# Two modulated layers: Hyena and attention mixer, then product-key expert lookup

A Trainium2 kernel in Tile, and a series of changes to it. Each change is traced through the code, then its result is given.

The kernel keeps the activations `x` in SBUF, transposed to 128 partitions by 8 blocks by 512 tokens, and runs two layers of a mixer followed by a product-key expert stage. Startup computes the first modulation values and the first layer's filters; later modulation, filter and routing work is written as generators, which `pull` and `next` interleave with the weight matmuls at trace time. Weights stream through `load_next` and `prep_next`, which split each block into a high and a low part, and `mm3` makes three matmuls of the parts. Every PSUM tile comes from one pool with tag `b` and eight one-bank slots. Dependencies follow from the traced order of reads and writes of each tile, and a slot returns once all accesses of its tile are done.

## The inputs

The reference program's inputs, by name, type and shape:

~~~text
x_prompt: float32 [1, 256, 1024]
x_sample: float32 [1, 256, 1024]
c_prompt: float32 [1, 1024]
c_sample: float32 [1, 1024]
w_mod: float32 [2, 1024, 6144]
b_mod: float32 [2, 6144]
g_norm1: float32 [2, 1024]
g_norm2: float32 [2, 1024]
w_in: float32 [2, 1024, 4352]
conv_w: float32 [2, 3, 1536]
conv_b: float32 [2, 1536]
f_w1: float32 [2, 33, 64]
f_b1: float32 [2, 64]
f_freq: float32 [2, 64]
f_w2: float32 [2, 64, 64]
f_b2: float32 [2, 64]
f_w3: float32 [2, 64, 2048]
f_bias: float32 [2, 2, 512]
q_gain: float32 [2, 64]
k_gain: float32 [2, 64]
sink: float32 [2, 8]
w_pa: float32 [2, 512, 1024]
w_pb: float32 [2, 512, 1024]
w_out: float32 [2, 1024, 1024]
peer_wq: float32 [2, 1024, 2048]
peer_k1: float32 [2, 128, 128]
peer_k2: float32 [2, 128, 128]
peer_u: float32 [2, 16384, 1024]
peer_v: float32 [2, 16384, 1024]
~~~

## The kernel

This version passes the check below. Parts that the changes do not touch are left out, as marked.

~~~python
import math
from contextlib import ExitStack
import numpy as np
import concourse.bass as bass
import concourse.tile as tile
from concourse import mybir
from concourse._compat import with_exitstack
import concourse._compat as _compat
def _warn_once_fixed(msg, *args, **kwargs):
    pass
_compat.warn_once_per_call_stack = _warn_once_fixed
_compat.log.warn_once_per_call_stack = _warn_once_fixed
F32 = mybir.dt.float32
F32R = mybir.dt.float32r
BF16 = mybir.dt.bfloat16
RIGHT = 'right'
F16 = mybir.dt.float16
U32 = mybir.dt.uint32
AF = mybir.ActivationFunctionType
OP = mybir.AluOpType
AX = mybir.AxisListType
PSUM = bass.MemoryType.PSUM
DRAM = bass.MemoryType.DRAM
L = 2
T = 512
TS = 256
NT = 4
TD = 384
ND = TD // 16
VG = 8
NC = 64
CAND = ((0, 0, 1, 16), (16, 1, 4, 8), (40, 4, 8, 4), (56, 8, 16, 1))
GSCALE = 32768.0
GU = 128
R0 = 104
GEND = 101
GT_RATE = 2.0
D = 1024
KD = 8
HYW = 512
NH = 8
TOPK = 16
EPS = 1e-6
MAGIC = 12582912.0
# ... lines 45 to 48 left out
PI_LO = 3.1415925
NEG = -1.0e30
NEG_TOP = -3.0e38
N_IN = 35
# ... lines 53 to 55 left out
def trunk(ctx, tc, xT, cT, c_rows, w_mod0, w_modT, cols, w_in, f_w1, f_w2, f_w3, w_pab, w_out, w_q, k12, u_tab, v_tab, u_rows,
          c_mat, c_zt, c_dec, c_dft, c_idft, c_rope, c_mask, yT):
    nc = tc.nc
    E = ctx.enter_context
    pers = E(tc.tile_pool(name="pers", bufs=1))
    wp = E(tc.tile_pool(name="wp", bufs=2))
    ps = E(tc.tile_pool(name="ps", bufs=8, space=PSUM))
    dp = E(tc.tile_pool(name="dp", bufs=1, space=DRAM))
    v_rows = v_tab.rearrange("l c p n -> (l c p) n")
    def pool(**kw):
        return tc.tile_pool(reuse_waits="tile", **kw)
    def bank(shape, name="b"):
        return ps.tile(shape, F32, name=name, tag="b")
    def split(h, lo, src):
        nc.scalar.copy(h, src)
        return nc.vector.tensor_sub(lo, src, h.bitcast(F32))
    V_ORDER = list(range(R0, 128)) + list(range(R0))
# ... lines 73 to 86 left out
    LOADS, PREPS = 3, 2
    def load_next():
        src, l, i, n = order[st["load"]]
        r = wp.tile([128, 1024], F32, name="wraw", bufs=LOADS + 1)
        raw[st["load"]] = r
        nc.sync.dma_start(r, src[l, i])
        st["load"] += 1
    def prep_next():
        j = st["prep"]
        src, l, i, n = order[j]
        while st["load"] < min(len(order), j + LOADS + 1):
            load_next()
        wh = wp.tile([128, 1024], F32R, name="wh", bufs=PREPS + 1)
        wl = wp.tile([128, 1024], F32R, name="wl", bufs=PREPS + 1)
        st["last"] = split(wh, wl, raw.pop(j)).ins
        ready[j] = (wh, wl)
        st["prep"] += 1
    def weight(src, l, i):
        j = st["use"]
        assert order[j][0].tensor.name == src.tensor.name and order[j][1:3] == (l, i), (order[j], i)
        while st["prep"] < min(len(order), j + PREPS + 1):
            prep_next()
        st["use"] += 1
        return ready.pop(j)
    def mm3(out, a, b, first, last):
        nc.tensor.matmul(out, lhsT=a[0], rhs=b[1], start=first, stop=False)
        nc.tensor.matmul(out, lhsT=a[0], rhs=b[0], start=False, stop=False)
        nc.tensor.matmul(out, lhsT=a[1], rhs=b[0], start=False, stop=last)
    def mm3_chunk(out, w, rhs, k0=0, k1=KD, n=T):
        for k in range(k0, k1):
            mm3(out, (w[0][:, k * 128:(k + 1) * 128], w[1][:, k * 128:(k + 1) * 128]),
                (rhs[0][:, k - k0, :n], rhs[1][:, k - k0, :n]), k == k0, k == k1 - 1)
    def rsqrt(pool, out, src, scale, name):
        shape = list(src.shape)
        m = pool.tile(shape, F32, name=name + "m")
        nc.vector.tensor_scalar(m, src, scale, EPS, op0=OP.mult, op1=OP.add)
        s = pool.tile(shape, F32, name=name + "s")
        nc.scalar.activation(s, m, AF.Sqrt)
        nc.vector.reciprocal(out, s)
        nc.vector.tensor_mul(s, out, out)
        nc.vector.tensor_mul(s, s, m)
        nc.vector.tensor_scalar(s, s, -0.5, 1.5, op0=OP.mult, op1=OP.add)
        nc.vector.tensor_mul(out, out, s)
    def run_all(gen):
        for _ in gen:
            pass
    def pull(gen, budget):
        while gen is not None and budget > 0:
            c = next(gen, None)
            if c is None:
                return None
            budget -= c
        return gen
    x = pers.tile([128, KD, T], F32, name="x")
    col = [pers.tile([128, N_COLS], F32, name=f"col{l}") for l in range(L)]
    mats = pers.tile([128, 388], F32, name="mats")
# ... lines 143 to 145 left out
    iota2 = pers.tile([128, 128, 2], F16, name="iota2")
    hH = pers.tile([128, KD, T], F32R, name="hH")
    hL = pers.tile([128, KD, T], F32R, name="hL")
    modc = [pers.tile([128, 48, 2], F32, name=f"modc{l}") for l in range(L)]
    gain = [pers.tile([128, 2, KD, 2], F32, name=f"gain{l}") for l in range(L)]
    flt_d = [[dp.tile([128, 4, HYW], F32, name=f"flt_d{l}{o}") for o in range(2)] for l in range(L)]
    a_d = [dp.tile([128 // VG, 128, VG, TD], F32, name=f"a_d{l}") for l in range(L)]
    g_d = [dp.tile([ND, 128, 128, 16], F32, name=f"g_d{l}") for l in range(L)]
    def mod_finish(l, lo, hi):
        m = modc[l][:, lo:hi, :]
        nc.vector.tensor_add(m, m, col[l][:, C_BMOD + lo:C_BMOD + hi, None].to_broadcast([128, hi - lo, 2]))
        for part, (sc0, g0) in enumerate(((8, C_G1), (32, C_G2))):
            if lo <= sc0 < hi:
                nc.vector.scalar_tensor_tensor(gain[l][:, part], modc[l][:, sc0:sc0 + 8, :], 1.0,
                                               col[l][:, g0:g0 + 8, None].to_broadcast([128, 8, 2]),
                                               op0=OP.add, op1=OP.mult)
    def modulation(todo, mp, cb, bufs):
        ws = {}
        def fetch(n):
            if n < len(todo):
                w = mp.tile([128, 1024], F32, name="mraw", bufs=bufs)
                nc.sync.dma_start(w, w_modT[todo[n][0], todo[n][1]])
                ws[n] = w
        for n in range(bufs - 1):
            fetch(n)
        for n, (l, j) in enumerate(todo):
            fetch(n + bufs - 1)
            w = ws.pop(n)
            for s in range(2):
                junk = mp.tile([128, 1024], BF16, name="junk")
                nc.vector.scalar_tensor_tensor(junk, w, 1.0, cb[:, s, :], op0=OP.mult, op1=OP.mult,
                                               accum_out=modc[l][:, j, s:s + 1])
            if j % 8 == 7:
                mod_finish(l, j - 7, j + 1)
            yield 1
    def load_cb(pool):
        cb = pool.tile([128, 2, D], F32, name="cb")
        nc.sync.dma_start(cb, c_rows[None].to_broadcast([128, 2, D]))
        nc.scalar.activation(cb, cb, AF.Silu)
        return cb
    def sine(pool, out, p, b, f):
        a = pool.tile([64, TS], F32, name="sa")
        nc.vector.tensor_scalar(a, p, b, f, op0=OP.add, op1=OP.mult)
        k = pool.tile([64, TS], F32, name="sk")
        nc.vector.tensor_scalar(k, a, INV2PI, MAGIC, op0=OP.mult, op1=OP.add)
        nc.vector.tensor_scalar(k, k, -MAGIC, None, op0=OP.add)
        for c in (PI2_A, PI2_B, PI2_C):
            nc.vector.scalar_tensor_tensor(a, k, -c, a, op0=OP.mult, op1=OP.add)
        nc.vector.tensor_scalar(a, a, PI_LO, -PI_LO, op0=OP.min, op1=OP.max)
        nc.scalar.activation(out, a, AF.Sin)
    def filter_inputs(l, fp):
        t = dict(zt=fp.tile([64, TS], F32, name="zt"), w12=fp.tile([64, 2, 64], F32, name="w12"),
                 w3=fp.tile([64, 4, HYW], F32, name="w3"), dec=fp.tile([128, 2, HYW], F32, name="dec"),
                 dft=fp.tile([128, 2, 512], F32, name="dftf"))
        nc.sync.dma_start(t["zt"], c_zt)
        nc.sync.dma_start(t["w12"][:, 0, :], f_w1[l])
        nc.sync.dma_start(t["w12"][:, 1, :], f_w2[l])
        nc.sync.dma_start(t["w3"], f_w3[l].rearrange("k (j n) -> k j n", j=4))
        nc.sync.dma_start(t["dec"], c_dec)
        nc.sync.dma_start(t["dft"], c_dft)
        return t
    def filters(l, fp, t):
        w12, w3, dec, dft = t["w12"], t["w3"], t["dec"], t["dft"]
        p = bank([64, TS], "fmlp")
        nc.tensor.matmul(p, lhsT=w12[:, 0, :], rhs=t["zt"], start=True, stop=True)
        a1 = fp.tile([64, TS], F32, name="a1")
        sine(fp, a1, p, col[l][0:64, C_FB1:C_FB1 + 1], col[l][0:64, C_FF:C_FF + 1])
        yield 1
        p = bank([64, TS], "fmlp2")
        nc.tensor.matmul(p, lhsT=w12[:, 1, :], rhs=a1, start=True, stop=True)
        a2 = fp.tile([64, TS], F32, name="a2")
        sine(fp, a2, p, col[l][0:64, C_FB2:C_FB2 + 1], col[l][0:64, C_FF:C_FF + 1])
        yield 1
        es = []
        for o in range(2):
            e = fp.tile([128, 2, 2, HYW], F32, name="e", bufs=2)
            for t in range(2):
                hd = []
                for d in range(2):
                    p = bank([128, HYW], "fh")
                    nc.tensor.matmul(p, lhsT=a2[:, t * 128:(t + 1) * 128], rhs=w3[:, 2 * o + d, :],
                                     start=True, stop=True)
                    h = fp.tile([128, HYW], F32, name=f"h{d}")
                    nc.vector.tensor_mul(h, p, dec[:, t, :])
                    if d == 1 and t == 0:
                        nc.vector.memset(h[0:1, :], 0.0)
                    hd.append(h)
                for s, op in enumerate((OP.add, OP.subtract)):
                    nc.vector.tensor_tensor(e[:, t, s, :], hd[0], hd[1], op=op)
                yield 1
            es.append(e)
        yield "dft"
        for o, e in enumerate(es):
            for s in range(2):
                fs = fp.tile([128, 2, HYW], F32, name="fst", bufs=2)
                for f in range(2):
                    p = bank([128, HYW], "fd")
                    c0 = s * 256 + f * 128
                    for t in range(2):
                        nc.tensor.matmul(p, lhsT=dft[:, t, c0:c0 + 128], rhs=e[:, t, s, :],
                                         start=t == 0, stop=t == 1)
                    nc.scalar.copy(fs[:, f, :], p)
                    yield 1
                nc.scalar.dma_start(flt_d[l][o][:, 2 * s:2 * s + 2, :], fs)
    def norm(l, part, hq=None, filler=None):
        with pool(name=f"nm{l}{part}", bufs=1) as np_:
            pt = [bank([128, 2], "ss") for _ in range(NT)]
            for k in range(KD):
                sq = np_.tile([128, T], F32, name="sq", bufs=3)
                nc.scalar.activation(sq, x[:, k, :], AF.Square)
                for t in range(NT):
                    nc.tensor.matmul(pt[t], lhsT=sq[:, t * 128:(t + 1) * 128], rhs=ones,
                                     start=k == 0, stop=k == KD - 1)
            ssum = np_.tile([128, NT], F32, name="ssum")
            for t in range(NT):
                nc.vector.tensor_copy(ssum[:, t:t + 1], pt[t][:, 0:1])
            r = np_.tile([128, NT], F32, name="r")
            rsqrt(np_, r, ssum, 1.0 / D, "r")
            rb = bank([128, T], "rb")
            for t in range(NT):
                nc.tensor.transpose(rb[:, t * 128:(t + 1) * 128], r[:, t:t + 1].to_broadcast([128, 128]), ident)
            sh = (0, 24)[part]
            for k in range(KD):
                t1 = np_.tile([128, T], F32, name="t1", bufs=3)
                half = [(slice(s * TS, (s + 1) * TS), modc[l][:, sh + k, s:s + 1], gain[l][:, part, k, s:s + 1])
                        for s in range(2)]
                for c, B, A in half:
                    nc.vector.scalar_tensor_tensor(t1[:, c], x[:, k, c], A, rb[:, c], op0=OP.mult, op1=OP.mult)
                for c, B, A in half:
                    nc.scalar.activation(hH[:, k, c], t1[:, c], AF.Identity, bias=B)
                if hq is not None:
                    nc.scalar.activation(hq[:, k, :], t1[:, TD:], AF.Identity, bias=half[1][1])
                for c, B, A in half:
                    nc.vector.scalar_tensor_tensor(hL[:, k, c], t1[:, c], B, hH[:, k, c].bitcast(F32),
                                                   op0=OP.add, op1=OP.subtract)
                filler = pull(filler, 2)
            run_all(filler or [])
    def row_copy(hrow, hq):
        for q in range(2):
            p = bank([128, 4, 128], "hn")
            for k in range(4):
                nc.tensor.transpose(p[:, k, :], hq[:, 4 * q + k, :], ident)
            nc.scalar.copy(hrow[:, q * 512:(q + 1) * 512], p.rearrange("p a b -> p (a b)"))
    def mixer(l, fx):
        with ExitStack() as mx:
            yp = mx.enter_context(pool(name=f"yp{l}", bufs=1))
            hy = yp.tile([128, 12, T], F32, name="hy")
            yb = yp.tile([128, 4, T], F32, name="yb")
            cb = load_cb(yp)
            dft = yp.tile([128, 2, 512], F32, name="dft")
            nc.sync.dma_start(dft, c_dft)
            idft = yp.tile([128, 4, TS], F32, name="idft")
            nc.sync.dma_start(idft, c_idft)
            F = yp.tile([128, 4, HYW], F32, name="F")
            md = modulation([(l, j) for j in range(16, 48)] + [(l + 1, j) for j in range(16) if l + 1 < L], yp, cb, 2)
            def proj(i):
                p = bank([128, T], "zin")
                mm3_chunk(p, weight(w_in, l, i), (hH, hL))
                return p
            def conv(i):
                p = proj(7 + i).rearrange("p (s t) -> p s t", s=2)
                o = hy[:, i, :].rearrange("p (s t) -> p s t", s=2)
                cw = [col[l][:, C_CW + 12 * j + i:C_CW + 12 * j + i + 1] for j in range(3)]
                nc.scalar.activation(o, p, AF.Identity, bias=col[l][:, C_CB + i:C_CB + i + 1], scale=cw[1])
                nc.vector.scalar_tensor_tensor(o[:, :, 1:], p[:, :, :TS - 1], cw[0], o[:, :, 1:],
                                               op0=OP.mult, op1=OP.add)
                nc.vector.scalar_tensor_tensor(o[:, :, :TS - 1], p[:, :, 1:], cw[2], o[:, :, :TS - 1],
                                               op0=OP.mult, op1=OP.add)
# ... lines 314 to 322 left out
            sx = ExitStack()
            sp = sx.enter_context(pool(name=f"sp{l}", bufs=4))
            sgs = {}
            def gate(i):
                sgs[i] = []
                for j in range(2):
                    p = proj(19 + 2 * i + j)
                    s = sp.tile([128, T], F32, name=f"sg{j}")
                    nc.scalar.activation(s, p, AF.Sigmoid)
                    sgs[i].append(s)
            with pool(name=f"hp{l}", bufs=1) as hp:
                for n, _ in enumerate(hyena(l, hp, hy, dft, idft, F)):
                    if n in (2, 5, 8):
                        gate(n // 3)
                    md = pull(md, 1)
            m = hy[:, 4:12, :]
            with sx, pool(name=f"mg{l}", bufs=1) as mp:
                yaH, yaL, ybH, ybL = (mp.tile([128, 4, T], F32R, name=f"y{i}") for i in range(4))
# ... lines 341 to 343 left out
                for i in range(4):
                    split(yaH[:, i, :], yaL[:, i, :], hy[:, i, :])
                for i in range(KD):
                    w = weight(w_pab, l, i)
                    sg = sgs.pop(i)
                    for j, y in ((1, (ybH, ybL)), (0, (yaH, yaL))):
                        p = bank([128, T], "pab")
                        mm3_chunk(p, w, y, 4 * j, 4 * j + 4)
                        nc.vector.tensor_mul(sg[j], sg[j], p)
                    nc.vector.tensor_add(m[:, i, :], sg[0], sg[1])
                    if i + 4 < KD:
                        gate(i + 4)
                    md = pull(md, 2)
            fl = None
            if l + 1 < L:
                fp = fx.enter_context(pool(name=f"flt{l + 1}", bufs=1, side=RIGHT))
                fl = filters(l + 1, fp, filter_inputs(l + 1, fp))
            for i in range(KD):
                split(hH[:, i, :], hL[:, i, :], m[:, i, :])
            for i in range(KD):
                p = bank([128, T], "out")
                mm3_chunk(p, weight(w_out, l, i), (hH, hL))
                residual(l, 16, i, p, 0, T)
                md = pull(md, 2)
                if fl is not None and i < 6:
                    next(fl)
            run_all(md or [])
            if fl is not None:
                assert next(fl) == "dft"
            return fl
    def residual(l, at, i, p, t0, t1):
        for s in range(2):
            a, b = max(t0, s * TS), min(t1, (s + 1) * TS)
            if a < b:
                nc.vector.scalar_tensor_tensor(x[:, i, a:b], p[:, a - t0:b - t0], modc[l][:, at + i, s:s + 1],
                                               x[:, i, a:b], op0=OP.mult, op1=OP.add)
    def attention(l, ap, proj, yb):
        rope = ap.tile([128, 2, TS], F32, name="rope")
        nc.sync.dma_start(rope, c_rope)
        mask = ap.tile([128, 2, TS], F32, name="mask")
        nc.sync.dma_start(mask, c_mask)
        cosb = rope[:, 0:1, :].to_broadcast([128, 2, TS])
        sinb = rope[:, 1:2, :].to_broadcast([128, 2, TS])
        qk = ap.tile([128, 6, T], F32, name="qk")
        pss = bank([128, NT, 6, 2], "qss")
        for n, i in enumerate((4, 5, 0, 1, 2, 3)):
            p = proj(n)
            sq = ap.tile([128, T], F32, name="qsq", bufs=2)
            nc.scalar.activation(sq, p, AF.Square)
            g = C_QG if i < 4 else C_KG
            nc.vector.tensor_scalar(qk[:, i, :], p, col[l][:, g:g + 1], None, op0=OP.mult)
            for t in range(NT):
                nc.tensor.matmul(pss[:, t, i, :], lhsT=sq[:, t * 128:(t + 1) * 128], rhs=halves,
                                 start=True, stop=True)
        p = proj(6)
        vT = ap.tile([128, T], F32, name="vT")
        nc.scalar.copy(vT, p)
        r = ap.tile([128, NT, 6, 2], F32, name="rq")
        rsqrt(ap, r, pss, 1.0 / 64, "rq")
        rq8 = ap.tile([128, NT, 4, 2], F32, name="rq8")
        nc.vector.tensor_scalar(rq8, r[:, :, 0:4, :], 0.125, None, op0=OP.mult)
        yield 1
        for i in (4, 5, 0, 1, 2, 3):
# ... lines 407 to 414 left out
            rs = ap.tile([128, 2, TS], F32, name="rs", bufs=2)
# ... lines 416 to 424 left out
        vt = ap.tile([128, NT, 128], F32, name="vt")
        nc.scalar.copy(vt, p)
        sink = col[l][:, C_SINK:C_SINK + NH]
        def soft(t):
            s0 = (t // 2) * TS
            s = ap.tile([128, NH, TS], F32, name="s", bufs=2)
# ... lines 431 to 441 left out
            m = ap.tile([128, NH], F32, name="m", bufs=2)
            nc.vector.tensor_reduce(m, s, axis=AX.X, op=OP.max)
            nc.vector.tensor_max(m, m, sink)
            es = ap.tile([128, NH], F32, name="es", bufs=2)
# ... lines 446 to 448 left out
            z = ap.tile([128, NH], F32, name="z", bufs=2)
# ... lines 450 to 455 left out
        def values(t, s):
            po = bank([128, 4, 128], "o")
            pts = []
            def pv(c, pt):
                for j in range(2):
                    for k in range(2):
                        kv = (c // 2) * 64
                        nc.tensor.matmul(po[j * 64:(j + 1) * 64, c, :],
                                         lhsT=vt[:, (t // 2) * 2 + k, kv:kv + 64], rhs=pt[:, j, k, :],
                                         start=k == 0, stop=k == 1)
            for c in range(4):
# ... lines 467 to 470 left out
                pt = ap.tile([128, 2, 2, 128], F32, name="pt", bufs=2)
# ... lines 472 to 477 left out
        S = {0: soft(0)}
# ... lines 479 to 485 left out
    def hyena(l, hp, hy, dft, idft, F):
        def spectrum(o, s):
            u = hp.tile([128, 2, HYW], F32, name="u", bufs=2)
# ... lines 489 to 494 left out
            Y = {}
            for f in range(2):
                U = []
# ... lines 498 to 503 left out
                for j in range(2):
                    a = hp.tile([128, HYW], F32, name="y", bufs=8)
                    b = hp.tile([128, HYW], F32, name="yb", bufs=2)
# ... lines 507 to 511 left out
        def inverse(o, s, Y):
            tc_ = slice(s * TS, (s + 1) * TS)
            for c in range(0, 4, 2):
# ... lines 515 to 520 left out
                cy = hp.tile([128, 2, TS], F32, name="cy", bufs=2)
# ... lines 522 to 526 left out
        for o in range(2):
# ... lines 528 to 533 left out
            Y = []
# ... lines 535 to 540 left out
    def top16(src, scr, v, ix):
        nc.vector.max(out=v[:, 0:8], in_=src)
        nc.vector.match_replace(out=scr, in_to_replace=v[:, 0:8], in_values=src, imm_value=NEG_TOP)
        nc.vector.max(out=v[:, 8:16], in_=scr)
        nc.vector.max_index(out=ix[:, 0:8], in_max=v[:, 0:8], in_values=src)
        nc.vector.max_index(out=ix[:, 8:16], in_max=v[:, 8:16], in_values=scr)
    def queries(l, val, ixu, hrow, hq):
        with pool(name=f"qp{l}", bufs=1) as qp:
            kk = qp.tile([128, 2, 128], F32, name="kk")
            nc.sync.dma_start(kk, k12[l])
            def scores(q, h, j):
                p = bank([128, NT, 128], "sc")
                for t in range(NT):
                    nc.tensor.matmul(p[:, t, :], lhsT=q[:, t * 128:(t + 1) * 128], rhs=kk[:, j, :],
                                     start=True, stop=True)
                s = qp.tile([128, NT, 128], F32, name="sc", bufs=3)
                nc.scalar.copy(s, p)
                for t in range(NT):
                    scr = qp.tile([128, 128], F32, name="scr", bufs=2)
                    top16(s[:, t, :], scr, val[:, t, j, h, :], ixu[:, t, j, h, :])
            last = None
            for h in range(NH):
                for j in range(2):
                    p = bank([128, T], "q")
                    mm3_chunk(p, weight(w_q, l, 2 * h + j), (hH, hL))
                    q = qp.tile([128, T], F32, name="qT", bufs=2)
# ... lines 567 to 573 left out
    ROUTED = 1000.0
    def route(rp, val, ixu, t, eg):
        HB = 4
        shp = [128, HB, TOPK, TOPK]
        io16 = iota[:, None, None, 0:TOPK].to_broadcast(shp)
        ixf = rp.tile([128, 2, NH, TOPK], F32, name="ixf", bufs=1)
        nc.vector.tensor_copy(ixf, ixu[:, t])
        vs = rp.tile([128, NH, TOPK], F32, name="vs", bufs=1)
        ic = rp.tile([128, NH, TOPK], U32, name="ic", bufs=1)
        cand = rp.tile([128, NH, NC], F32, name="cand")
        for at, i0, i1, n in CAND:
            sh = [128, NH, i1 - i0, n]
            nc.vector.tensor_tensor(cand[:, :, at:at + (i1 - i0) * n].rearrange("p h (i j) -> p h i j", j=n),
                                    val[:, t, 0, :, i0:i1, None].to_broadcast(sh),
                                    val[:, t, 1, :, None, 0:n].to_broadcast(sh), op=OP.add)
        yield 1.4
        for h in range(NH):
            scr = rp.tile([128, NC], F32, name="scr2", bufs=1)
            top16(cand[:, h], scr, vs[:, h], ic[:, h])
            if h % 2:
                yield 1.4
        q = rp.tile([128, NH, TOPK], F32, name="rq", bufs=1)
        nc.vector.tensor_copy(q, ic)
        ui = rp.tile([128, 2, NH, TOPK], U32, name="ui", bufs=1)
        for n in range(2):
            nc.vector.tensor_scalar(ui[:, n], ic, 3 - n, None, op0=OP.logical_shift_right)
        ij = rp.tile([128, 2, NH, TOPK], F32, name="ij", bufs=1)
        w = rp.tile([128, 2, NH, TOPK], F32, name="rw", bufs=1)
        nc.vector.tensor_copy(w, ui)
        I, J, w0, w1 = ij[:, 0], ij[:, 1], w[:, 0], w[:, 1]
        nc.vector.tensor_scalar(I, w0, -1.0, 0.0, op0=OP.add, op1=OP.max)
        nc.vector.scalar_tensor_tensor(I, w1, -6.0, I, op0=OP.add, op1=OP.max)
        nc.vector.scalar_tensor_tensor(I, q, -48.0, I, op0=OP.add, op1=OP.max)
        nc.vector.tensor_scalar(w0, I, 8.0, 8.0, op0=OP.mult, op1=OP.add)
        nc.vector.scalar_tensor_tensor(w0, I, 16.0, w0, op0=OP.mult, op1=OP.min)
        nc.vector.tensor_scalar(w1, I, 4.0, 24.0, op0=OP.mult, op1=OP.add)
        nc.vector.tensor_tensor(w0, w0, w1, op=OP.min)
        nc.vector.scalar_tensor_tensor(w0, I, 48.0, w0, op0=OP.add, op1=OP.min)
        nc.vector.tensor_sub(J, q, w0)
        yield 2.6
        for h0 in range(0, NH, HB):
            hs = slice(h0, h0 + HB)
            for j in range(2):
                oh = rp.tile(shp, F32, name="oh")
                nc.vector.tensor_tensor(oh, ij[:, j, hs, :, None].to_broadcast(shp), io16, op=OP.is_equal)
                nc.vector.tensor_mul(oh, oh, ixf[:, j, hs, None, :].to_broadcast(shp))
                yield 2.3
                nc.vector.tensor_reduce(eg[:, j, hs], oh, axis=AX.X, op=OP.add)
                yield 1.2
        nc.vector.tensor_sub(eg[:, 2], vs, vs[:, :, 0:1].to_broadcast([128, NH, TOPK]))
        nc.scalar.activation(eg[:, 2], eg[:, 2], AF.Exp)
        z = rp.tile([128, NH], F32, name="zg", bufs=1)
        nc.vector.tensor_reduce(z, eg[:, 2], axis=AX.X, op=OP.add)
        nc.vector.reciprocal(z, z)
        nc.vector.tensor_mul(eg[:, 2], eg[:, 2], z[:, :, None].to_broadcast([128, NH, TOPK]))
        yield 1.0
    def route_tiles(l, rp, rb, val, ixu, tiles):
        for t in range(TD // 128):
            while len(tiles) > 1:
                yield 1.0
            eg = rp.tile([128, 3, NH, TOPK], F32, name="eg", bufs=1)
            yield from route(rp, val, ixu, t, eg)
            p = bank([128, 3, 128], "egT")
            for j in range(3):
                nc.tensor.transpose(p[:, j, :], eg[:, j].rearrange("p a b -> p (a b)"), ident)
            E16 = rb.tile([128, 2, 128], F16, name="E16", bufs=2)
            gs = rb.tile([128, 3, 128], F32, name="gs", bufs=2)
            g16 = rb.tile([128, 2, 128], F16, name="g16", bufs=2)
            nc.vector.tensor_copy(E16, p[:, 0:2])
# ... lines 643 to 646 left out
            nc.vector.tensor_copy(gs[:, 1], g16[:, 1])
            tiles.append((t, E16, gs, g16))
            yield 1.2
    def gates(l, rp, tiles):
        stg = {}
        late = []
        def finish(t, b, g, oh, o1, o1v):
            p = bank([128, 4, 128], "G")
            for k in range(4):
                for n in range(2):
                    nc.tensor.matmul(p[:, k, :], lhsT=oh[:, 1, k // 2, :, k % 2],
                                     rhs=o1[:, k, n, :] if k < 2 else o1v[:, n, :, k % 2],
                                     start=n == 0, stop=n == 1)
            if g == 0:
                stg[b] = rp.tile([128, 128, 16], F32, name="stg", bufs=2)
# ... lines 662 to 665 left out
        for tt in range(TD // 128):
            while not tiles:
                yield 1
            t, E16, gs, g16 = tiles[0]
            for b in range(8):
                for g in range(4):
                    t0 = b * 16 + g * 4
                    oh = rp.tile([128, 2, 2, 128, 2], F16, name="o12", bufs=3)
                    o1 = rp.tile([128, 2, 2, 128], F16, name="o1", bufs=2)
                    o1v = rp.tile([128, 2, 128, 2], F16, name="o1v", bufs=2)
# ... lines 676 to 691 left out
    def gathered(l, gp, rp, val, ixu, hrow, yrow):
        eg = gp.tile([128, 3, NH, TOPK], F32, name="egl")
# ... lines 694 to 696 left out
        idx = gp.tile([128, 128], U32, name="idx")
        nc.vector.tensor_scalar(ef[:, 0], ef[:, 0], 128.0, float(l * 16384), op0=OP.mult, op1=OP.add)
        nc.vector.tensor_add(idx, ef[:, 0], ef[:, 1])
        a = gp.tile([128, 128], F32, name="ga")
        rows = {}
        seq = [(tab, j) for tab in (u_rows, v_rows) for j in range(128)]
        AHEAD = 3
        def fetch(i):
            tab, j = seq[i]
            r = gp.tile([128, D], F32, name="row", bufs=AHEAD + 1)
            nc.gpsimd.indirect_dma_start(out=r[:, :], out_offset=None, in_=tab[:, :],
                                         in_offset=bass.IndirectOffsetOnAxis(ap=idx[:, j:j + 1], axis=0))
            rows[i] = r
# ... lines 710 to 726 left out
    def peer(l, hrow, hq):
        with ExitStack() as px:
            gp = px.enter_context(pool(name=f"gp{l}", bufs=1))
            yrow = gp.tile([128, D], F32, name="yrow")
            ra = ExitStack()
            rp = ra.enter_context(pool(name=f"ra{l}", bufs=1, side=RIGHT))
            val = rp.tile([128, NT, 2, NH, TOPK], F32, name="val")
            ixu = rp.tile([128, NT, 2, NH, TOPK], U32, name="ixu")
# ... lines 735 to 745 left out
            def fetch(c):
                if c % 4 == 0 and c < R0:
                    a4 = vp.tile([128, 4, TD], F32, name="va4", bufs=2)
                    nc.sync.dma_start(a4, a_d[l][c // VG, :, c % VG:c % VG + 4, :])
                    ablk[c // 4] = a4
                if c % VG == 0:
                    g4 = vp.tile([128, ND, VG, 16], F32, name="vg4", bufs=2)
                    nc.sync.dma_start(g4, g_d[l][:, :, c:c + VG, :].rearrange("b p c t -> p b c t"))
                    gblk[c // VG] = g4
            def prep(n):
                if n + 4 < 128:
                    fetch(V_ORDER[n + 4])
                c = V_ORDER[n]
                a4, g4 = res[c // 4] if c >= R0 else ablk[c // 4], gblk[c // VG]
                wf = vp.tile([128, TD], F32, name="wf", bufs=2)
                nc.vector.tensor_mul(wf.rearrange("p (b t) -> p b t", t=16),
                                     a4[:, c % 4, :].rearrange("p (b t) -> p b t", t=16), g4[:, :, c % VG, :])
                sH = vp.tile([128, TD], F32R, name="sH", bufs=3)
                sL = vp.tile([128, TD], F32R, name="sL", bufs=3)
                split(sH, sL, wf)
                return sH, sL
            done = 0
            gq = 0
            for c in range(128):
                p = bank([128, TD], "a")
                mm3_chunk(p, weight(u_tab, l, c), (hH, hL), n=TD)
                if c < R0:
                    if c % 2 == 0:
                        a2 = rb.tile([128, 2, TD], F32, name="a2", bufs=2)
# ... lines 775 to 777 left out
                else:
                    if c % 4 == 0:
                        res[c // 4] = rs.tile([128, 4, TD], F32, name=f"res{c // 4}")
                    nc.scalar.activation(res[c // 4][:, c % 4, :], p, AF.Gelu)
                if done == 0:
                    b = 2.6
                    while b > 0 and not done:
                        e = next(ga)
                        b -= e
                        if e == ROUTED:
                            done, c0 = 1, c
                else:
                    rt = pull(rt, 0.7 if tiles else 2.6)
                    if tiles or gq:
                        if gq == 0:
                            c1 = c
                            gq = 1
                        while gt is not None and gq - 1 < 100 * (c + 1 - c1) / (GEND - c1):
                            gt = pull(gt, 1)
                            gq += 1
                    with tc.issue_after(st["last"]):
                        while done - 1 < GU * (c - c0) / (127 - c0):
                            next(ga)
                            done += 1
                if rt is None and vp is None:
                    ra.close()
                    vp = vx.enter_context(pool(name=f"vp{l}", bufs=1, side=RIGHT))
                if c == R0 - 1:
                    assert rt is None and gt is None
                    gx.close()
                    rs = px.enter_context(pool(name=f"rs{l}", bufs=1))
                if c == 116:
                    for n in range(4):
                        fetch(V_ORDER[n])
            with vx:
                y = [bank([128, TD], f"y{d}") for d in range(KD)]
                ready_s = [prep(0)]
                for n in range(128):
                    w = weight(v_tab, l, V_ORDER[n])
                    if n + 1 < 128:
                        ready_s.append(prep(n + 1))
                    s = ready_s.pop(0)
                    for d in range(KD):
                        ds_ = slice(d * 128, (d + 1) * 128)
                        mm3(y[d], (w[0][:, ds_], w[1][:, ds_]), s, n == 0, n == 127)
                    with tc.issue_after(st["last"]):
                        while done - 1 < min(256, GU + (256 - GU) * (n + 1) / 124):
                            next(ga)
                            done += 1
                run_all(ga)
                for q in range(2):
                    for d in range(4 * q, 4 * q + 4):
                        residual(l, 40, d, y[d], 0, TD)
                    p = bank([128, 4, 128], "yt")
                    for d in range(4):
                        nc.tensor.transpose(p[:, d, :], yrow[:, (4 * q + d) * 128:(4 * q + d + 1) * 128], ident)
                    for d in range(4):
                        residual(l, 40, 4 * q + d, p[:, d, :], TD, T)
    with pool(name="f0", bufs=1) as fp:
        mx = ExitStack()
        mp = mx.enter_context(pool(name="m0", bufs=1))
        ct = mp.tile([128, KD, 2], F32, name="ct")
        nc.sync.dma_start(ct, cT)
        fin = filter_inputs(0, fp)
        cb = load_cb(mp)
        sct = mp.tile([128, KD, 2], F32, name="sct")
        nc.scalar.activation(sct, ct, AF.Silu)
        md = modulation([(0, j) for j in range(8, 16)], mp, cb, 3)
        wsh = []
        for j in range(8):
            w = mp.tile([128, 1024], F32, name=f"wsh{j}")
            nc.sync.dma_start(w, w_mod0[j])
            wsh.append(w)
            if j == 0:
                nc.sync.dma_start(mats, c_mat)
            if j % 2:
                nc.sync.dma_start(x[:, j - 1:j + 1, :], xT[:, j - 1:j + 1, :])
        nc.sync.dma_start(col[1], cols[1])
        fl = filters(0, fp, fin)
        p = bank([128, 8, 2], "mod")
        for j in range(8):
            fl = pull(fl, 1) if j < 6 else fl
            md = pull(md, 1)
            for k in range(KD):
                nc.tensor.matmul(p[:, j, :], lhsT=wsh[j][:, k * 128:(k + 1) * 128], rhs=sct[:, k, :],
                                 start=k == 0, stop=k == KD - 1)
        nc.vector.tensor_copy(modc[0][:, 0:8, :], p)
        mod_finish(0, 0, 8)
        run_all(md or [])
        assert next(fl) == "dft"
        mx.close()
        nc.vector.tensor_copy(iota2, iota[:, :, None].to_broadcast([128, 128, 2]))
        norm(0, 0, filler=fl)
    fx = ExitStack()
    for l in range(L):
        fl = mixer(l, fx)
        with pool(name=f"hr{l}", bufs=1) as hrp, fx:
            hrow = hrp.tile([128, D], F32, name="hrow")
            hq = hrp.tile([128, KD, 128], F32, name="hq")
            norm(l, 1, hq, filler=fl)
            fx.close()
            peer(l, hrow, hq)
        if l + 1 < L:
            norm(l + 1, 0)
    for k in range(0, KD, 2):
        nc.sync.dma_start(yT[:, k:k + 2, :], x[:, k:k + 2, :])
def _constants():
    f32 = np.float32
    p = np.arange(128)
    ident = np.eye(128)
    rot = np.zeros((128, 128))
    for m in range(128):
        if m % 64 < 32:
            rot[m + 32, m] = -1.0
        else:
            rot[m - 32, m] = 1.0
    blk = (p[:, None] // 64 == p[None, :] // 64).astype(float)
    iota = np.broadcast_to(p[None, :].astype(float), (128, 128))
    mats = np.concatenate([ident, rot, iota, blk[:, 0:128:64], np.ones((128, 2))], axis=1).astype(f32)
    t = np.arange(TS, dtype=f32) / f32(TS - 1)
    w = (f32(2.0 * math.pi) * np.arange(TS, dtype=f32)[:, None] / f32(TS)).astype(f32)
# ... lines 899 to 903 left out
    dec = np.exp((-t[:, None] * np.abs(deltas)).astype(f32).astype(np.float64))
    dec = dec.reshape(2, 128, HYW).transpose(1, 0, 2).astype(f32)
    n = 2 * TS - 1
    k = np.arange(TS)
    th = 2.0 * math.pi * ((k[:, None] * k[None, :]) % n) / n
    dft = np.concatenate([np.cos(th), np.sin(th)], axis=1)
    dft = dft.reshape(2, 128, 512).transpose(1, 0, 2).astype(f32)
    wf = np.where(k == 0, 1.0, 2.0)[:, None] / n
    idft = np.concatenate([np.cos(th) * wf, np.sin(th) * wf], axis=0)
    idft = idft.reshape(4, 128, TS).transpose(1, 0, 2).astype(f32)
    inv = (10000.0 ** (-np.arange(0, 64, 2) / 64.0)).astype(f32)
    ra = (np.arange(TS, dtype=f32)[:, None] * inv[None, :]).astype(f32).astype(np.float64)
    rope = np.stack([np.tile(np.cos(ra).T, (4, 1)), np.tile(np.sin(ra).T, (4, 1))], axis=1).astype(f32)
    i = p[:, None, None] + 128 * np.arange(2)[None, :, None]
    mask = np.where(np.abs(i - k[None, None, :]) <= 128, 0.0, NEG).astype(f32)
    return dict(c_mat=mats, c_zt=zt, c_dec=dec, c_dft=dft, c_idft=idft, c_rope=rope, c_mask=mask)
def _chunks(w):
    l, k, n = w.shape
    return w.reshape(l, k // 128, 128, n // 128, 128).transpose(0, 3, 2, 1, 4).reshape(l, n // 128, 128, k)
def _arrays(a):
    a = {k: np.asarray(v) for k, v in a.items()}
    out = {}
    x = np.concatenate([a["x_prompt"][0], a["x_sample"][0]], axis=0)
    out["xT"] = x.T.reshape(KD, 128, T).transpose(1, 0, 2)
    c = np.concatenate([a["c_prompt"], a["c_sample"]], axis=0)
    out["cT"] = c.T.reshape(KD, 128, 2).transpose(1, 0, 2)
    out["c_rows"] = c
    out["w_mod0"] = _chunks(a["w_mod"][:, :, :D])[0]
    out["w_modT"] = a["w_mod"].transpose(0, 2, 1).reshape(L, 48, 128, D)
    cols = np.zeros((L, 128, N_COLS), np.float32)
    def put(at, w):
        w = w.reshape(L, -1, 128)
        cols[:, :, at:at + w.shape[1]] = w.transpose(0, 2, 1)
    put(C_BMOD, a["b_mod"])
    put(C_G1, a["g_norm1"])
# ... lines 939 to 944 left out
    for at, n in ((C_FB1, "f_b1"), (C_FF, "f_freq"), (C_FB2, "f_b2")):
        put(at, np.concatenate([a[n]] * 2, axis=1))
    cols[:, :, C_SINK:C_SINK + NH] = a["sink"][:, None, :]
    out["cols"] = cols
    w = a["w_in"]
    hy, q, k, v, ga, gb = np.split(w, [1536, 2048, 2176, 2304, 3328], axis=2)
    kd = np.concatenate([k[:, :, 0:64], k[:, :, 0:64], k[:, :, 64:], k[:, :, 64:]], axis=2)
    gate = np.stack([ga.reshape(L, D, KD, 128), gb.reshape(L, D, KD, 128)], axis=3).reshape(L, D, 2 * D)
    out["w_in"] = _chunks(np.concatenate([kd, q, v, hy, gate], axis=2))
    w1 = np.zeros((L, 64, 64), np.float32)
    w1[:, :33] = a["f_w1"]
    out["f_w1"] = w1
    out["f_w2"] = a["f_w2"]
    out["f_w3"] = a["f_w3"]
    out["w_pab"] = _chunks(np.concatenate([a["w_pa"], a["w_pb"]], axis=1))
    out["w_out"] = _chunks(a["w_out"])
    out["w_q"] = _chunks(a["peer_wq"])
    out["k12"] = np.stack([a["peer_k1"].transpose(0, 2, 1), a["peer_k2"].transpose(0, 2, 1)], axis=2)
    u = a["peer_u"].reshape(L, 128, 128, KD, 128)
    out["u_tab"] = u.transpose(0, 1, 4, 3, 2).reshape(L, 128, 128, D)
    out["v_tab"] = a["peer_v"].reshape(L, 128, 128, D)
    out["u_rows"] = a["peer_u"].reshape(L * 128 * 128, D)
    out.update(_constants())
    return {k: np.ascontiguousarray(v) for k, v in out.items()}
def kernel(**inputs):
# ... lines 970 to 974 left out
    args = {n: nc.dram_tensor(n, v.shape, mybir.dt.from_np(v.dtype), kind="ExternalInput").ap()
            for n, v in arrays.items()}
    args["yT"] = nc.dram_tensor("yT", (128, KD, T), F32, kind="ExternalOutput").ap()
# ... lines 978 to 983 left out
~~~

## The check

Each version is built for the chip and then run in the instruction-level simulator with its race detector on. The run must end, and the outputs must be finite and agree with the reference within bounds. A version can fail by a data race (a PSUM bank conflict among them), a semaphore race, a deadlock, NaN or inf, wrong values, a read of memory that it has not written, or a refusal by the build. The simulator fills memory that was never written with NaN and refuses most reads of bytes that still belong to an earlier tile. Tile gives a tile its slot at its first write; tiles of one tag take their slots in the order in which the code first writes them, while other ready work may be reordered; a deadlock over slots is found when the kernel is built.

## Change 1, to the kernel above

~~~diff
--- before.py
+++ after.py
@@ -247,15 +247,22 @@
                     nc.scalar.copy(fs[:, f, :], p)
                     yield 1
                 nc.scalar.dma_start(flt_d[l][o][:, 2 * s:2 * s + 2, :], fs)
-    def norm(l, part, hq=None, filler=None):
-        with pool(name=f"nm{l}{part}", bufs=1) as np_:
-            pt = [bank([128, 2], "ss") for _ in range(NT)]
-            for k in range(KD):
-                sq = np_.tile([128, T], F32, name="sq", bufs=3)
-                nc.scalar.activation(sq, x[:, k, :], AF.Square)
-                for t in range(NT):
-                    nc.tensor.matmul(pt[t], lhsT=sq[:, t * 128:(t + 1) * 128], rhs=ones,
-                                     start=k == 0, stop=k == KD - 1)
+    def norm_sums(np_):
+        pt = [bank([128, 2], "ss") for _ in range(NT)]
+        for k in range(KD):
+            sq = np_.tile([128, T], F32, name="sq", bufs=3)
+            nc.scalar.activation(sq, x[:, k, :], AF.Square)
+            for t in range(NT):
+                nc.tensor.matmul(pt[t], lhsT=sq[:, t * 128:(t + 1) * 128], rhs=ones,
+                                 start=k == 0, stop=k == KD - 1)
+            yield pt
+    def norm(l, part, hq=None, filler=None, start=None):
+        with ExitStack() as nx:
+            if start is None:
+                np_ = nx.enter_context(pool(name=f"nm{l}{part}", bufs=1))
+                *_, pt = norm_sums(np_)
+            else:
+                np_, pt = start
             ssum = np_.tile([128, NT], F32, name="ssum")
             for t in range(NT):
                 nc.vector.tensor_copy(ssum[:, t:t + 1], pt[t][:, 0:1])
@@ -633,6 +640,8 @@
                 yield 1.0
             eg = rp.tile([128, 3, NH, TOPK], F32, name="eg", bufs=1)
             yield from route(rp, val, ixu, t, eg)
+            yield 10.0
+            yield 10.0
             p = bank([128, 3, 128], "egT")
             for j in range(3):
                 nc.tensor.transpose(p[:, j, :], eg[:, j].rearrange("p a b -> p (a b)"), ident)
@@ -795,6 +804,8 @@
                         while gt is not None and gq - 1 < 100 * (c + 1 - c1) / (GEND - c1):
                             gt = pull(gt, 1)
                             gq += 1
+                    if not gq:
+                        c0 = c
                     with tc.issue_after(st["last"]):
                         while done - 1 < GU * (c - c0) / (127 - c0):
                             next(ga)
@@ -928,7 +939,7 @@
     c = np.concatenate([a["c_prompt"], a["c_sample"]], axis=0)
     out["cT"] = c.T.reshape(KD, 128, 2).transpose(1, 0, 2)
     out["c_rows"] = c
-    out["w_mod0"] = _chunks(a["w_mod"][:, :, :D])[0]
+    out["w_mod0"] = a["w_mod"][0, :, :D].reshape(KD, 128, D)
     out["w_modT"] = a["w_mod"].transpose(0, 2, 1).reshape(L, 48, 128, D)
     cols = np.zeros((L, 128, N_COLS), np.float32)
     def put(at, w):
~~~

The change splits the sum phase of `norm` into a generator `norm_sums`, adds two 10.0 yields per tile in `route_tiles`, holds `c0` at `c` until `gq` is set, and stores `w_mod0` as row blocks. Two things are to be checked: whether `rt` and `gt` are both exhausted by `c == R0 - 1`, and whether the startup matmuls read `wsh[j]` in the layout `w_mod0` now has.

`route` yields 15 times, and `route_tiles` adds two yields of 10.0 and one of 1.2: 18 per tile, 54 for the three tiles of `TD // 128`, besides the 1.0 yields spent while `len(tiles) > 1`. Each 10.0 ends the pull that draws it, so `rt` needs at most six more values of `c`. `gq - 1 < 100 * (c + 1 - c1) / (GEND - c1)` asks for 100 pulls of `gt` by `c == 100` for any `c1` below `GEND`. This pacing moves instructions in time and leaves their operands alone.

`w_mod0[j]` now holds weight rows `j * 128 + p` with all 1024 columns. The startup loop still multiplies `lhsT=wsh[j][:, k * 128:(k + 1) * 128]` by `rhs=sct[:, k, :]`, and `cT` puts condition element `k * 128 + p` on partition p.

For the seven `k` other than `j`, weight row `j * 128 + p` meets condition element `k * 128 + p`, and the eight trips add eight different column blocks into `p[:, j, :]`. The shape is still 8 by 128 by 1024, so nothing refuses it. The sums become `modc[0][:, 0:8, :]`, the shift `B` that `norm(0, 0)` adds into `hH`, and both outputs come out wrong.

Verdict: it gives wrong values.

Result: the version gave wrong values.

~~~text
output 0 (1, 256, 1024): relative error 6.047e-01 (under 2e-2 is asked for); farthest at (0, 85, 739): -102.09738159179688 for -545.3856811523438
output 1 (1, 256, 1024): relative error 5.932e-01 (under 2e-2 is asked for); farthest at (0, 89, 615): -36.766944885253906 for -485.95770263671875
~~~

## Change 2, to the kernel above

~~~diff
--- before.py
+++ after.py
@@ -247,15 +247,22 @@
                     nc.scalar.copy(fs[:, f, :], p)
                     yield 1
                 nc.scalar.dma_start(flt_d[l][o][:, 2 * s:2 * s + 2, :], fs)
-    def norm(l, part, hq=None, filler=None):
-        with pool(name=f"nm{l}{part}", bufs=1) as np_:
-            pt = [bank([128, 2], "ss") for _ in range(NT)]
-            for k in range(KD):
-                sq = np_.tile([128, T], F32, name="sq", bufs=3)
-                nc.scalar.activation(sq, x[:, k, :], AF.Square)
-                for t in range(NT):
-                    nc.tensor.matmul(pt[t], lhsT=sq[:, t * 128:(t + 1) * 128], rhs=ones,
-                                     start=k == 0, stop=k == KD - 1)
+    def norm_sums(np_):
+        pt = [bank([128, 2], "ss") for _ in range(NT)]
+        for k in range(KD):
+            sq = np_.tile([128, T], F32, name="sq", bufs=3)
+            nc.scalar.activation(sq, x[:, k, :], AF.Square)
+            for t in range(NT):
+                nc.tensor.matmul(pt[t], lhsT=sq[:, t * 128:(t + 1) * 128], rhs=ones,
+                                 start=k == 0, stop=k == KD - 1)
+            yield pt
+    def norm(l, part, hq=None, filler=None, start=None):
+        with ExitStack() as nx:
+            if start is None:
+                np_ = nx.enter_context(pool(name=f"nm{l}{part}", bufs=1))
+                *_, pt = norm_sums(np_)
+            else:
+                np_, pt = start
             ssum = np_.tile([128, NT], F32, name="ssum")
             for t in range(NT):
                 nc.vector.tensor_copy(ssum[:, t:t + 1], pt[t][:, 0:1])
@@ -633,6 +640,8 @@
                 yield 1.0
             eg = rp.tile([128, 3, NH, TOPK], F32, name="eg", bufs=1)
             yield from route(rp, val, ixu, t, eg)
+            yield 10.0
+            yield 10.0
             p = bank([128, 3, 128], "egT")
             for j in range(3):
                 nc.tensor.transpose(p[:, j, :], eg[:, j].rearrange("p a b -> p (a b)"), ident)
@@ -795,6 +804,8 @@
                         while gt is not None and gq - 1 < 100 * (c + 1 - c1) / (GEND - c1):
                             gt = pull(gt, 1)
                             gq += 1
+                    if not gq:
+                        c0 = c
                     with tc.issue_after(st["last"]):
                         while done - 1 < GU * (c - c0) / (127 - c0):
                             next(ga)
@@ -833,41 +844,45 @@
                         nc.tensor.transpose(p[:, d, :], yrow[:, (4 * q + d) * 128:(4 * q + d + 1) * 128], ident)
                     for d in range(4):
                         residual(l, 40, 4 * q + d, p[:, d, :], TD, T)
-    with pool(name="f0", bufs=1) as fp:
-        mx = ExitStack()
-        mp = mx.enter_context(pool(name="m0", bufs=1))
-        ct = mp.tile([128, KD, 2], F32, name="ct")
-        nc.sync.dma_start(ct, cT)
-        fin = filter_inputs(0, fp)
-        cb = load_cb(mp)
-        sct = mp.tile([128, KD, 2], F32, name="sct")
-        nc.scalar.activation(sct, ct, AF.Silu)
-        md = modulation([(0, j) for j in range(8, 16)], mp, cb, 3)
-        wsh = []
-        for j in range(8):
-            w = mp.tile([128, 1024], F32, name=f"wsh{j}")
-            nc.sync.dma_start(w, w_mod0[j])
-            wsh.append(w)
-            if j == 0:
-                nc.sync.dma_start(mats, c_mat)
-            if j % 2:
-                nc.sync.dma_start(x[:, j - 1:j + 1, :], xT[:, j - 1:j + 1, :])
-        nc.sync.dma_start(col[1], cols[1])
-        fl = filters(0, fp, fin)
-        p = bank([128, 8, 2], "mod")
-        for j in range(8):
-            fl = pull(fl, 1) if j < 6 else fl
-            md = pull(md, 1)
+    with pool(name="f0", bufs=1) as fp, pool(name="n0", bufs=1) as np_:
+        with pool(name="m0", bufs=1) as mp:
+            ct = mp.tile([128, KD, 2], F32, name="ct")
+            nc.sync.dma_start(ct, cT)
+            cb = load_cb(mp)
+            sct = mp.tile([128, KD, 2], F32, name="sct")
+            nc.scalar.activation(sct, ct, AF.Silu)
+            fl = filters(0, fp, filter_inputs(0, fp))
+            next(fl)
+            md = modulation([(0, j) for j in range(8, 16)], mp, cb, 4)
+            sums = norm_sums(np_)
+            rows = [bank([2, 512], "mod") for _ in range(2)]
             for k in range(KD):
-                nc.tensor.matmul(p[:, j, :], lhsT=wsh[j][:, k * 128:(k + 1) * 128], rhs=sct[:, k, :],
-                                 start=k == 0, stop=k == KD - 1)
-        nc.vector.tensor_copy(modc[0][:, 0:8, :], p)
-        mod_finish(0, 0, 8)
-        run_all(md or [])
+                next(md)
+                w = mp.tile([128, 1024], F32, name="wsh", bufs=5)
+                nc.sync.dma_start(w, w_mod0[k])
+                if k == 0:
+                    nc.sync.dma_start(mats, c_mat)
+                if k % 2 == 0:
+                    nc.sync.dma_start(x[:, k:k + 2, :], xT[:, k:k + 2, :])
+                for i in range(2):
+                    nc.tensor.matmul(rows[i], lhsT=sct[:, k, :], rhs=w[:, i * 512:(i + 1) * 512],
+                                     start=k == 0, stop=k == KD - 1)
+                pt = next(sums)
+                if k < 5:
+                    next(fl)
+            nc.sync.dma_start(col[1], cols[1])
+            mrow = mp.tile([2, 1024], F32, name="mrow")
+            for i in range(2):
+                nc.scalar.copy(mrow[:, i * 512:(i + 1) * 512], rows[i])
+            p = bank([128, 8, 2], "modT")
+            for j in range(8):
+                nc.tensor.transpose(p[:, j, :], mrow[:, j * 128:(j + 1) * 128], ident[0:2, 0:2])
+            nc.vector.tensor_copy(modc[0][:, 0:8, :], p)
+            mod_finish(0, 0, 8)
+            run_all(md)
         assert next(fl) == "dft"
-        mx.close()
         nc.vector.tensor_copy(iota2, iota[:, :, None].to_broadcast([128, 128, 2]))
-        norm(0, 0, filler=fl)
+        norm(0, 0, filler=fl, start=(np_, pt))
     fx = ExitStack()
     for l in range(L):
         fl = mixer(l, fx)
@@ -928,7 +943,7 @@
     c = np.concatenate([a["c_prompt"], a["c_sample"]], axis=0)
     out["cT"] = c.T.reshape(KD, 128, 2).transpose(1, 0, 2)
     out["c_rows"] = c
-    out["w_mod0"] = _chunks(a["w_mod"][:, :, :D])[0]
+    out["w_mod0"] = a["w_mod"][0, :, :D].reshape(KD, 128, D)
     out["w_modT"] = a["w_mod"].transpose(0, 2, 1).reshape(L, 48, 128, D)
     cols = np.zeros((L, 128, N_COLS), np.float32)
     def put(at, w):
~~~

The change rebuilds startup to accumulate modulation as two row banks alongside `norm_sums`, transposes `mrow` into `modc[0]`, stores `w_mod0` by row blocks, and alters pacing in `route_tiles` and `peer`. Two things are to be checked: whether the eight `b` slots suffice while `pt` and `rows` stay live beside the banks of `filters`, and whether `w_mod0[k]` and `sct[:, k, :]` cover the same contraction rows.

Tag `b` has eight slots. `fmlp` is written first, by the `next(fl)` ahead of the loop; at `k == 0` come the two of `rows`, then the four of `pt`, then `fmlp2`, and at `k` 1 to 4 two `fh` each. `rows` and `pt` hold six slots through the loop. `fmlp` and `fmlp2` are each read by the first instruction of `sine`, and each `fh` by one `tensor_mul`; none of these readers needs a held bank, so the other two slots keep returning. `modT` follows the copies into `mrow`, which free `rows`. A `[2, 512]` F32 tile fills one 2 KiB bank; per the Trainium skill's PSUM page a first matmul clears bits only in its own bank, so the six open groups stay apart.

`w_mod0[k]` row p is weight row `k * 128 + p`, and `sct[:, k, :]` holds condition element `k * 128 + p` on partition p. Eight trips therefore cover all 1024 contraction rows, for columns `i * 512` onward. Transpose `j` puts column `j * 128 + m` of `mrow` on partition m of `p[:, j, :]`, the layout of `modc[0]`.

Verdict: it passes the check.

Result: the version passed the check.

## Change 3, on top of change 2

~~~diff
--- before.py
+++ after.py
@@ -364,6 +364,7 @@
             fl = None
             if l + 1 < L:
                 fp = fx.enter_context(pool(name=f"flt{l + 1}", bufs=1, side=RIGHT))
+                nc.sync.dma_start(col[l + 1], cols[l + 1])
                 fl = filters(l + 1, fp, filter_inputs(l + 1, fp))
             for i in range(KD):
                 split(hH[:, i, :], hL[:, i, :], m[:, i, :])
@@ -640,8 +641,6 @@
                 yield 1.0
             eg = rp.tile([128, 3, NH, TOPK], F32, name="eg", bufs=1)
             yield from route(rp, val, ixu, t, eg)
-            yield 10.0
-            yield 10.0
             p = bank([128, 3, 128], "egT")
             for j in range(3):
                 nc.tensor.transpose(p[:, j, :], eg[:, j].rearrange("p a b -> p (a b)"), ident)
@@ -804,8 +803,6 @@
                         while gt is not None and gq - 1 < 100 * (c + 1 - c1) / (GEND - c1):
                             gt = pull(gt, 1)
                             gq += 1
-                    if not gq:
-                        c0 = c
                     with tc.issue_after(st["last"]):
                         while done - 1 < GU * (c - c0) / (127 - c0):
                             next(ga)
~~~

The change adds a load of `col[l + 1]` in `mixer` while keeping the startup load of `col[1]`, and removes the 10.0 yields in `route_tiles` and the `c0` update in `peer`. Two things are to be checked: whether the second write of `col[1]` is ordered against all its readers and leaves the same values, and whether `rt` and `gt` are exhausted by `c == R0 - 1`.

The added `nc.sync.dma_start(col[l + 1], cols[l + 1])` runs only for `l == 0`. It writes the same tile of `pers` as the startup load, from the same `cols[1]`, and takes no new slot. Its readers are `mod_finish` for layer 1, `sine` in `filters(l + 1, ...)` and later uses in layer 1. The access history makes the DMA wait for the first load and for readers traced before it, and makes readers traced after it wait for its completion. Every edge points back in traced order, so no circle forms, and a reader on either side finds the same bytes.

`route` yields 15 times and `route_tiles` now adds only the 1.2 besides its wait on `len(tiles)`: 16 per tile, two fewer. Each yield is at least 1.0, so a 0.7 pull takes one. Tiles arrive sooner and `c1` comes no later, while `gt` still gets 100 pulls by `c == 100`; `while not tiles` takes no extra pull. Both generators end before `c == R0 - 1`, which is 103. With `c0` left at the `ROUTED` step, the quota of `ga` still ends at `GU` for `c == 127`.

Verdict: it passes the check.

Result: the version passed the check.

## Change 4, on top of change 2

~~~diff
--- before.py
+++ after.py
@@ -943,7 +943,7 @@
     c = np.concatenate([a["c_prompt"], a["c_sample"]], axis=0)
     out["cT"] = c.T.reshape(KD, 128, 2).transpose(1, 0, 2)
     out["c_rows"] = c
-    out["w_mod0"] = a["w_mod"][0, :, :D].reshape(KD, 128, D)
+    out["w_mod0"] = _chunks(a["w_mod"][:, :, :D])[0]
     out["w_modT"] = a["w_mod"].transpose(0, 2, 1).reshape(L, 48, 128, D)
     cols = np.zeros((L, 128, N_COLS), np.float32)
     def put(at, w):
~~~

The change builds `w_mod0` on the host with `_chunks` again, in place of the plain reshape into row blocks, and leaves the device code as it is. Two things are to be checked: whether the partitions and columns of `w_mod0[k]` are those that the matmuls into `rows` contract and index, and whether the transposes of `mrow` give `modc[0][:, 0:8, :]` the order `mod_finish` expects.

`_chunks` reorders a weight to column block, partition, row block, column. Hence `w_mod0[k][p, b * 128 + m]` is the element at weight row `b * 128 + p` and column `k * 128 + m`: the index `k` now picks an output block, and the free axis picks the contraction block. The device code uses `lhsT=sct[:, k, :]`, which holds condition element `k * 128 + p` on partition p, and `rhs=w[:, i * 512:(i + 1) * 512]`.

Column `b * 128 + m` of `rows` thus sums condition element `k * 128 + p` times weight row `b * 128 + p`, column `k * 128 + m`. For the seven `k` other than `b` the rows disagree, and eight different output columns are added together. The shape stays 8 by 128 by 1024, so the DMAs and the build accept it.

Transpose `j` moves `mrow` column `j * 128 + m` to partition m of `p[:, j, :]`, and `put(C_BMOD, a["b_mod"])` stores the bias in that order, so `mod_finish(0, 0, 8)` lines up. Its contents are wrong all the same: `modc[0][:, 0:8, :]` is the shift `B` in `norm`, which reaches `hH` and both outputs.

Verdict: it gives wrong values.

Result: the version gave wrong values.

~~~text
output 0 (1, 256, 1024): relative error 6.047e-01 (under 2e-2 is asked for); farthest at (0, 85, 739): -102.09660339355469 for -545.3856811523438
output 1 (1, 256, 1024): relative error 5.932e-01 (under 2e-2 is asked for); farthest at (0, 89, 615): -36.766563415527344 for -485.95770263671875
~~~
